# A transformer block with differential attention, mLSTM and routed expert layer

A Trainium2 kernel in Tile, and a series of changes to it. Each change is traced through the code, then its result is given.

The kernel normalises and modulates 512 tokens and keeps the transposed activations in `hpool` as high and low float32r parts. A loop over four `hp` passes then runs two differential-attention heads and two mLSTM heads each, gates them and adds them into `mrg`. TensorE multiplies into the PSUM tags `acc`, `tr` and `sc`, ScalarE and VectorE evacuate them, GpSimd does the rotary step and some elementwise work, and the SP and ACT queues load weights. After the output projection, a product-key router chooses 16 experts per head; 128 tokens gather their expert rows, while the other 384 go through a dense loop over 128 expert groups. Tile inserts the semaphores, and a tag with few slots makes a later tile wait for the release of an earlier one.

## The inputs

The reference program's inputs, by name, type and shape:

~~~text
x: float32 [1, 512, 1024]
c: float32 [1, 1024]
ada_w: float32 [1, 1024, 6144]
ada_b: float32 [1, 6144]
norm1_w: float32 [1, 1024]
norm2_w: float32 [1, 1024]
w_in: float32 [1, 1024, 8208]
conv_w: float32 [1, 4, 1024]
conv_b: float32 [1, 1024]
ml_i_bias: float32 [1, 8]
ml_f_bias: float32 [1, 8]
ml_norm_w: float32 [1, 1024]
lam_q1: float32 [1, 64]
lam_k1: float32 [1, 64]
lam_q2: float32 [1, 64]
lam_k2: float32 [1, 64]
subln_w: float32 [1, 128]
w_out: float32 [1, 1024, 1024]
peer_wq: float32 [1, 1024, 2048]
peer_keys: float32 [1, 8, 2, 128, 128]
peer_u: float32 [1, 16384, 1024]
peer_v: float32 [1, 16384, 1024]
final_norm_w: float32 [1024]
~~~

## The kernel

This version passes the check below.

~~~python
import math
from contextlib import ExitStack
import numpy as np
import concourse.bass as bass
import concourse.tile as tile
from concourse import mybir
from concourse._compat import with_exitstack
F32 = mybir.dt.float32
F32R = mybir.dt.float32r
BF16 = mybir.dt.bfloat16
F16 = mybir.dt.float16
I32 = mybir.dt.int32
U32 = mybir.dt.uint32
AF = mybir.ActivationFunctionType
OP = mybir.AluOpType
AX = mybir.AxisListType
PSUM = bass.MemoryType.PSUM
P = 128
S = 512
D = 1024
KD = D // P
NT = S // P
EPS = 1e-6
NH = 8
KEYS = 128
TOPK = 16
LAM_INIT = 0.8 - 0.6 * math.exp(-0.3 * 0)
BIG = 1.0e30
NEG = -3.0e38
O_QA, O_KA, O_VA, O_QM, O_KM, O_VM, O_OM, O_IP, O_FP, O_GA, O_GM = (
    0, 1024, 2048, 3072, 3584, 4096, 5120, 6144, 6152, 6160, 7184)
PAIRS = [TOPK // (i + 1) for i in range(TOPK)]
NC = sum(PAIRS)
NGA = 24
NGB = 5
QB = 1
@with_exitstack
def block_kernel(ctx: ExitStack, tc: tile.TileContext, a, out, dbg=None):
    nc = tc.nc
    dbg = dbg or {}
    V, A, G, T = nc.vector, nc.scalar, nc.gpsimd, nc.tensor
    ctx.enter_context(nc.allow_non_contiguous_dma("strided weight columns"))
    const = ctx.enter_context(tc.tile_pool(name="const", bufs=1))
    def ctile(shape, dt=F32, name=None):
        return const.tile(shape, dt, name=name)
    def bc(ap, shape):
        return ap.to_broadcast(shape)
    fx = ExitStack()
    fconst = fx.enter_context(tc.tile_pool(name="fconst", bufs=1, side="right"))
    def ftile(shape, dt=F32, name=None):
        return fconst.tile(shape, dt, name=name)
    diff = ftile([P, P], I32, "diff")
    G.iota(diff, pattern=[[1, P]], base=0, channel_multiplier=-1)
    ident = ctile([P, P], F32, "ident")
    V.tensor_scalar(ident, diff, 0.0, None, op0=OP.is_equal)
    identb = ftile([P, P], BF16, "identb")
    V.tensor_copy(identb, ident)
    mask_qk = ftile([P, P], BF16, "mask_qk")
    V.tensor_scalar(mask_qk, diff, 0.0, -BIG, op0=OP.is_gt, op1=OP.mult)
    mask_kq = ftile([P, P], BF16, "mask_kq")
    V.tensor_scalar(mask_kq, diff, 0.0, -BIG, op0=OP.is_lt, op1=OP.mult)
    ones = ftile([P, P], F32, "ones")
    V.memset(ones, 1.0)
    nhalf = ctile([P, 32], F32, "nhalf")
    V.memset(nhalf, -0.5)
    sel2 = ftile([8, 4, 2, 64], F32, "sel2")
    V.tensor_copy(sel2.rearrange("h a b d -> h (a b) d"), bc(ident[0:8, 0:8, None], [8, 8, 64]))
    def load_const(name, shape, src, eng=None):
        t = ftile(shape, F32, name)
        (eng or A).dma_start(t, src)
        return t
    cT = load_const("cT", [P, KD], a["cT"], nc.sync)
    adabT = load_const("adabT", [P, 48], a["adabT"])
    n1w = load_const("n1w", [P, KD], a["n1T"])
    n2w = load_const("n2w", [P, KD], a["n2T"])
    cos_t = load_const("cos_t", [P, NT, 8], a["cos"])
    sin_t = load_const("sin_t", [P, NT, 8], a["sin"])
    convw = load_const("convw", [P, KD, 4], a["convw"])
    convb = load_const("convb", [P, KD], a["convb"])
    ib = load_const("ib", [8, 1], a["ib"])
    fb = load_const("fb", [8, 1], a["fb"])
    lamv = load_const("lamv", [1, 4, 64], a["lamv"])
    subw = ftile([P, P], F32, "subw")
    A.dma_start(subw, a["subln_w"].partition_broadcast(P))
    V.tensor_scalar(subw, subw, 1.0 - LAM_INIT, None, op0=OP.mult)
    gt1 = ftile([P, D], F32, "gt1")
    gt2 = ctile([P, D], F32, "gt2")
    sh2 = ftile([P, KD], F32, "sh2")
    sc2 = ftile([P, KD], F32, "sc2")
    lp = ftile([1, 2, 64], F32, "lp")
    V.tensor_tensor(lp, lamv[:, 0::2, :], lamv[:, 1::2, :], op=OP.mult)
    ls = ftile([1, 2], F32, "ls")
    V.tensor_reduce(ls, lp, axis=AX.X, op=OP.add)
    le = ftile([1, 2], F32, "le")
    A.activation(le, ls, AF.Exp)
    nl = ftile([1, 1], F32, "nl")
    V.tensor_tensor(nl, le[:, 1:2], le[:, 0:1], op=OP.subtract)
    V.tensor_scalar(nl, nl, LAM_INIT, None, op0=OP.subtract)
    cond = ftile([P, KD], F32, "cond")
    A.activation(cond, cT, AF.Silu)
    def rstd(dst, ssq, n, width):
        V.tensor_scalar(dst, ssq, 1.0 / n, EPS, op0=OP.mult, op1=OP.add)
        G.tensor_tensor(dst, dst, nhalf[:, 0:width], op=OP.pow)
    hpool = ctx.enter_context(tc.tile_pool(name="hpool", bufs=1))
    wpool = ctx.enter_context(tc.tile_pool(name="wpool", bufs=1))
    def wtiles(kind, name):
        return (wpool.tile([P, D], F32, tag=f"w_raw{kind}", bufs=2, name=f"raw_{name}"),
                wpool.tile([P, D], F32R, tag=f"w_hi{kind}", bufs=2, name=f"hi_{name}"),
                wpool.tile([P, D], F32R, tag=f"w_lo{kind}", bufs=2, name=f"lo_{name}"))
    dram = ctx.enter_context(tc.tile_pool(name="dram", bufs=1, space=bass.MemoryType.DRAM))
    x1_dram = dram.tile([S, D], F32, name="x1_dram")
    ps_acc = ctx.enter_context(tc.tile_pool(name="ps_acc", bufs=2, space=PSUM))
    def split(hi, lo, src, eng=V):
        A.copy(hi, src)
        eng.tensor_tensor(lo, src, hi.bitcast(F32), op=OP.subtract)
    px = ExitStack()
    ps_tr = px.enter_context(tc.tile_pool(name="ps_tr", bufs=2, space=PSUM))
    ps_sc = px.enter_context(tc.tile_pool(name="ps_sc", bufs=2, space=PSUM))
    def acc_tile(name):
        return ps_acc.tile([P, 512], F32, tag="acc", name=name)
    def tr_tile(name):
        return ps_tr.tile([P, 512], F32, tag="tr", name=name)
    sh1 = ftile([P, KD], F32, "sh1")
    sc1 = ftile([P, KD], F32, "sc1")
    neglam = ftile([P, 1], F32, "neglam")
    mprev = ftile([8, NT + 1], F32, "mprev")
    M = ftile([8, S], F32, "M")
    iw = ftile([8, S], F32, "iw")
    RT = ftile([P, NT, 72], F32, "RT")
    hT_hi = hpool.tile([P, KD, S], F32R, tag="hT_hi", name="hT_hi")
    hT_lo = hpool.tile([P, KD, S], F32R, tag="hT_lo", name="hT_lo")
    w_in = a["w_in"]
    def load_w(src, cols, name, kinds=(0, 1), eng=V):
        parts = [], []
        n = 256 // len(cols)
        for k4 in range(0, KD, 4):
            raw, hi, lo = wtiles(kinds[k4 // 4], f"{name}_{k4}")
            r = raw.rearrange("p (k c) -> p k c", k=4)
            for i, c0 in enumerate(cols):
                nc.sync.dma_start(r[:, :, i * n:(i + 1) * n], src[k4 * P:(k4 + 4) * P, c0:c0 + n].rearrange(
                    "(k p) c -> p k c", p=P))
            split(hi, lo, raw, eng)
            for dst, t_ in zip(parts, (hi, lo)):
                dst.extend(t_[:, k * 256:(k + 1) * 256] for k in range(4))
        return parts
    def mm3(ps, l_hi, l_lo, r_hi, r_lo, start, stop):
        T.matmul(ps, l_hi, r_hi, start=start, stop=False)
        T.matmul(ps, l_hi, r_lo, start=False, stop=False)
        T.matmul(ps, l_lo, r_hi, start=False, stop=stop)
    def proj_tok(w, act_hi, act_lo, name):
        whi, wlo = w
        for t2 in range(NT // 2):
            ps = acc_tile(f"pt_{name}_{t2}").rearrange("p (t c) -> p t c", t=2)
            for u in range(2):
                t = t2 * 2 + u
                for k in range(KD):
                    mm3(ps[:, u], act_hi[:, k, t * P:(t + 1) * P], act_lo[:, k, t * P:(t + 1) * P],
                        whi[k], wlo[k], k == 0, k == KD - 1)
            yield t2, ps
    def proj_tr(w, j, act_hi, act_lo, name):
        whi, wlo = w
        ps = acc_tile(f"pr_{name}_{j}")
        for k in range(KD):
            mm3(ps, whi[k][:, j * P:(j + 1) * P], wlo[k][:, j * P:(j + 1) * P],
                act_hi[:, k], act_lo[:, k], k == 0, k == KD - 1)
        return ps
    def ada_step(acc, w, k):
        if k == 0:
            V.tensor_scalar(acc, w, cond[:, 0:1], None, op0=OP.mult)
        else:
            V.scalar_tensor_tensor(acc, w, cond[:, k:k + 1], acc, op0=OP.mult, op1=OP.add)
    def ada_cols(acc, n, b0, dst):
        ps = tr_tile(f"adac_{b0}")
        for k in range(n):
            T.matmul(ps[:, k:k + 1], acc[:, k * P:(k + 1) * P], ones[:, 0:1], start=True, stop=True)
        V.tensor_tensor(dst, ps[:, 0:n], adabT[:, b0:b0 + n], op=OP.add)
    with tc.tile_pool(name="start", bufs=1, side="right") as sp:
        xts = []
        for t in range(NT):
            xt = sp.tile([P, D], F32, name=f"xt{t}")
            nc.sync.dma_start(xt, a["x"][t * P:(t + 1) * P, :])
            xts.append(xt)
        accs = [sp.tile([P, D], F32, name=f"ada_acc{i}") for i in range(2)]
        for i in range(2):
            for k in range(KD):
                w = sp.tile([P, D], F32, tag="ada_w", bufs=4, name="ada_w")
                nc.sync.dma_start(w, a["ada_w"][k * P:(k + 1) * P, i * D:(i + 1) * D])
                ada_step(accs[i], w, k)
        ssq1 = sp.tile([P, NT], F32, name="ssq1")
        rs1 = sp.tile([P, NT], F32, name="rs1")
        junk = sp.tile([P, D], BF16, name="junk")
        xT = sp.tile([P, KD, S], F32, name="xT")
        for t in range(NT):
            A.activation(junk, xts[t], AF.Square, accum_out=ssq1[:, t:t + 1])
        rstd(rs1, ssq1, D, NT)
        for t in range(NT):
            G.tensor_scalar(xts[t], xts[t], rs1[:, t:t + 1], None, op0=OP.mult)
        for k in range(KD):
            ps = tr_tile("xTp")
            for t in range(NT):
                T.transpose(ps[:, t * P:(t + 1) * P], xts[t][:, k * P:(k + 1) * P], ident)
            A.copy(xT[:, k], ps)
        ada_cols(accs[0], KD, 0, sh1)
        ada_cols(accs[1], KD, 8, sc1)
        V.scalar_tensor_tensor(sc1, sc1, 1.0, n1w, op0=OP.add, op1=OP.mult)
        for k in range(KD):
            V.tensor_scalar(xT[:, k], xT[:, k], sc1[:, k:k + 1], sh1[:, k:k + 1], op0=OP.mult, op1=OP.add)
            split(hT_hi[:, k], hT_lo[:, k], xT[:, k])
        psl = tr_tile("psl")
        T.matmul(psl[:, 0:1], ones[0:1, :], nl, start=True, stop=True)
        V.tensor_copy(neglam, psl[:, 0:1])
        _, g_hi, g_lo = wtiles(0, "gate")
        g_hi, g_lo = [t_.rearrange("p (k c) -> p k c", k=KD) for t_ in (g_hi, g_lo)]
        graw = sp.tile([P, KD, 16], F32, name="graw")
        nc.sync.dma_start(graw, w_in[:, O_IP:O_IP + 16].rearrange("(k p) c -> p k c", p=P))
        G.memset(g_hi.bitcast(F32), 0.0)
        G.memset(g_lo.bitcast(F32), 0.0)
        for j in range(2):
            split(g_hi[:, :, j * 32:j * 32 + 8], g_lo[:, :, j * 32:j * 32 + 8], graw[:, :, j * 8:j * 8 + 8])
        psg = proj_tr([[t_[:, k] for k in range(KD)] for t_ in (g_hi, g_lo)], 0, hT_hi, hT_lo, "gate")
        Gr, lf, an, Fc = [sp.tile([8, S], F32, name=n) for n in ("Gr", "lf", "an", "Fc")]
        A.activation(Gr, psg[0:8, :], AF.Identity, bias=ib)
        A.activation(lf, psg[32:40, :], AF.Identity, bias=fb)
        V.scalar_tensor_tensor(an, lf, -1.0, lf, op0=OP.mult, op1=OP.min)
        A.activation(an, an, AF.Exp)
        V.tensor_scalar(an, an, 1.0, None, op0=OP.add)
        A.activation(an, an, AF.Ln)
        V.scalar_tensor_tensor(lf, lf, 0.0, an, op0=OP.min, op1=OP.subtract)
        R = sp.tile([P, S], F32, name="R")
        G.memset(R, 0.0)
        V.memset(mprev[:, 0:1], 0.0)
        for c in range(NT):
            cs = slice(c * P, (c + 1) * P)
            e = c * P + P - 1
            V.tensor_tensor_scan(Fc[:, cs], ones[0:8, :], lf[:, cs], 0.0, op0=OP.mult, op1=OP.add)
            V.tensor_tensor(Gr[:, cs], Gr[:, cs], Fc[:, cs], op=OP.subtract)
            V.tensor_tensor_scan(M[:, cs], Gr[:, cs], Gr[:, cs], mprev[:, c:c + 1], op0=OP.max, op1=OP.max)
            V.tensor_tensor(mprev[:, c + 1:c + 2], Fc[:, e:e + 1], M[:, e:e + 1], op=OP.add)
            V.tensor_scalar(iw[:, cs], M[:, cs], -1.0, mprev[:, c:c + 1], op0=OP.mult, op1=OP.add)
            V.tensor_scalar(R[32:40, cs], Gr[:, cs], M[:, e:e + 1], None, op0=OP.subtract)
        V.tensor_copy(R[0:8, :], Gr)
        V.tensor_tensor(an, Fc, M, op=OP.add)
        A.activation(iw, iw, AF.Exp)
        A.activation(R[32:40, :], R[32:40, :], AF.Exp)
        A.activation(R[64:72, :], an, AF.Exp, scale=-1.0)
        negM = M
        V.tensor_scalar(negM, M, -1.0, None, op0=OP.mult)
        ps = tr_tile("RTp")
        for c in range(NT):
            T.transpose(ps[:, c * P:c * P + P], R[:, c * P:(c + 1) * P], ident)
        V.tensor_copy(RT, ps.rearrange("p (c r) -> p c r", c=NT)[:, :, 0:72])
    mrgp = fx.enter_context(tc.tile_pool(name="merged", bufs=1))
    mrg = mrgp.tile([P, NT, D], F32, name="mrg")
    lx = ExitStack()
    lp = lx.enter_context(tc.tile_pool(name="mix", bufs=1))
    def ada_late():
        for nm, c0, b0 in (("sh2", 3072, 24), ("sc2", 4096, 32), ("gt1", 2048, 16), ("gt2", 5120, 40)):
            for j in range(2):
                acc = lp.tile([P, 512], F32, tag="ada_acc", bufs=1, name="ada_acc")
                for k in range(KD):
                    w = lp.tile([P, 512], F32, tag="ada_w", bufs=2, name="ada_w")
                    nc.sync.dma_start(w, a["ada_w"][k * P:(k + 1) * P, c0 + j * 512:c0 + (j + 1) * 512])
                    ada_step(acc, w, k)
                    yield
                if nm in ("sh2", "sc2"):
                    ada_cols(acc, 4, b0 + 4 * j, (sh2 if nm == "sh2" else sc2)[:, 4 * j:4 * j + 4])
                else:
                    row = lp.tile([P, 512], F32, tag="ada_w", bufs=2, name="ada_row")[0:1]
                    A.dma_start(row, a["ada_b"][0:1, b0 * P + j * 512:b0 * P + (j + 1) * 512])
                    ps = tr_tile("adar")
                    T.matmul(ps, ones, acc, start=True, stop=False)
                    T.matmul(ps, ones[0:1, :], row, start=False, stop=True)
                    A.copy((gt1 if nm == "gt1" else gt2)[:, j * 512:(j + 1) * 512], ps)
        V.scalar_tensor_tensor(sc2, sc2, 1.0, n2w, op0=OP.add, op1=OP.mult)
    late = ada_late()
    def proj(cols, name):
        w = load_w(w_in, cols, name)
        for t2, ps in proj_tok(w, hT_hi, hT_lo, name):
            yield slice(2 * t2, 2 * t2 + 2), ps
        for _ in range(2):
            next(late, None)
    a_hi = lp.tile([P, NT, S], F32R, name="a_hi")
    a_lo = lp.tile([P, NT, S], F32R, name="a_lo")
    G.memset(a_hi[:, 3, 256:384].bitcast(F32), 0.0)
    G.memset(a_lo[:, 3, 256:384].bitcast(F32), 0.0)
    junk = lp.tile([P, P], BF16, name="junk_s")
    def rope(q):
        v4 = q.rearrange("p t (c d) -> p t c d", d=64)
        x1_, x2_ = v4[:, :, :, 0:8], v4[:, :, :, 8:16]
        sh = [P, NT, 4, 8]
        cb, sb = bc(cos_t[:, :, None, :], sh), bc(sin_t[:, :, None, :], sh)
        r = lp.tile([P, 4] + sh[1:], F32, tag="t2k", bufs=3, name="rope")
        G.tensor_tensor(r[:, 0], x1_, cb, op=OP.mult)
        G.tensor_tensor(r[:, 1], x2_, sb, op=OP.mult)
        G.tensor_tensor(r[:, 2], x2_, cb, op=OP.mult)
        G.tensor_tensor(r[:, 3], x1_, sb, op=OP.mult)
        G.tensor_tensor(x1_, r[:, 0], r[:, 1], op=OP.subtract)
        G.tensor_tensor(x2_, r[:, 2], r[:, 3], op=OP.add)
    def attention(hp, y, ssq):
        q_sb = lp.tile([P, NT, 256], F32, tag="q_sb", bufs=1, name="q_sb")
        k_sb = lp.tile([P, NT, 256], F32, tag="k_sb", bufs=1, name="k_sb")
        v_hi = lp.tile([P, NT, 256], F32R, tag="v_hi", bufs=1, name="v_hi")
        v_lo = lp.tile([P, NT, 256], F32R, tag="v_lo", bufs=1, name="v_lo")
        for ts_, ps in proj((O_QA + hp * 256,), f"q{hp}"):
            A.activation(q_sb[:, ts_], ps, AF.Copy, scale=0.125)
        rope(q_sb)
        for ts_, ps in proj((O_KA + hp * 256,), f"k{hp}"):
            A.copy(k_sb[:, ts_], ps)
        rope(k_sb)
        for ts_, ps in proj((O_VA + hp * 256,), f"v{hp}"):
            split(v_hi[:, ts_], v_lo[:, ts_], ps)
        for u in range(2):
            h = 2 * hp + u
            us = slice(u * P, (u + 1) * P)
            parts = []
            for nm, src in (("q", q_sb), ("k", k_sb)):
                ps = tr_tile(f"{nm}T{h}")
                for t in range(NT):
                    T.transpose(ps[:, t * P:(t + 1) * P], src[:, t, us], ident)
                hi = lp.tile([P, S], F32R, tag=f"{nm}T_hi", bufs=QB, name=f"{nm}T_hi")
                lo = lp.tile([P, S], F32R, tag=f"{nm}T_lo", bufs=QB, name=f"{nm}T_lo")
                split(hi, lo, ps)
                parts += [hi, lo]
            qh, ql, kh, kl = parts
            rinv = lp.tile([P, NT, 2], F32, tag="rinv", bufs=2, name="rinv")
            for t in range(NT):
                n = (t + 1) * P
                sc = ps_sc.tile([P, 2, S], F32, tag="sc", name="sc")
                for c in range(2):
                    r = slice(c * 64, c * 64 + 64)
                    qs = slice(t * P, (t + 1) * P)
                    T.matmul(sc[:, c, 0:n], qh[r, qs], kh[r, 0:n], start=True, stop=False)
                    T.matmul(sc[:, c, 0:n], qh[r, qs], kl[r, 0:n], start=False, stop=False)
                    T.matmul(sc[:, c, 0:n], ql[r, qs], kh[r, 0:n], start=False, stop=False)
                    T.matmul(sc[:, c, n - P:n], identb, mask_qk, start=False, stop=True)
                nmx = lp.tile([P, 2], F32, tag="nmx", bufs=3, name="nmx")
                V.tensor_reduce(nmx, sc[:, :, 0:n], axis=AX.X, op=OP.max, negate=True)
                p = lp.tile([P, 2, S], F32, tag="p", bufs=2, name="p")
                sm = lp.tile([P, 2], F32, tag="sm", bufs=3, name="sm")
                for c in range(2):
                    A.activation(p[:, c, 0:n], sc[:, c, 0:n], AF.Exp, bias=nmx[:, c:c + 1],
                                 accum_out=sm[:, c:c + 1])
                V.reciprocal(rinv[:, t], sm)
                rr = lp.tile([P, 1], F32, tag="rr", bufs=3, name="rr")
                V.scalar_tensor_tensor(rr, sm[:, 0:1], rinv[:, t, 1:2], neglam, op0=OP.mult, op1=OP.mult)
                V.scalar_tensor_tensor(p[:, 0, 0:n], p[:, 1, 0:n], rr, p[:, 0, 0:n], op0=OP.mult, op1=OP.add)
                ps = tr_tile("aTp")
                for kb in range(t + 1):
                    T.transpose(ps[:, kb * P:(kb + 1) * P], p[:, 0, kb * P:(kb + 1) * P], ident)
                split(a_hi[:, 0:t + 1, t * P:(t + 1) * P], a_lo[:, 0:t + 1, t * P:(t + 1) * P],
                      ps[:, 0:n].rearrange("p (k q) -> p k q", q=P))
            po = tr_tile("po")
            for kb in range(NT):
                q0 = min(kb * P, 256)
                mm3(po[:, q0:S], v_hi[:, kb, us], v_lo[:, kb, us], a_hi[:, kb, q0:S], a_lo[:, kb, q0:S],
                    kb == 0, kb == NT - 1)
            oT = lp.tile([P, S], F32, tag="t2k", bufs=3, name="oT")
            A.copy(oT, po)
            pt = tr_tile("pt")
            for t in range(NT):
                T.transpose(pt[:, t * P:(t + 1) * P], oT[:, t * P:(t + 1) * P], ident)
            for t in range(NT):
                V.tensor_scalar(y[:, t, us], pt[:, t * P:(t + 1) * P], rinv[:, t, 0:1], None, op0=OP.mult)
                A.activation(junk, pt[:, t * P:(t + 1) * P], AF.Square, scale=rinv[:, t, 0:1],
                             accum_out=ssq[:, t, u:u + 1])
    def mlstm(hp, y, ssq):
        w = load_w(w_in, (O_QM + hp * P, O_KM + hp * P), f"m{hp}")
        qk = []
        for j in range(2):
            cc = hp + 4 * j
            ps = proj_tr(w, j, hT_hi, hT_lo, f"m{hp}")
            cv = lp.tile([P, S], F32, tag="cv", bufs=2, name="cv")
            V.tensor_scalar(cv, ps, convw[:, cc, 3:4], convb[:, cc:cc + 1], op0=OP.mult, op1=OP.add)
            for s in range(1, 4):
                V.scalar_tensor_tensor(cv[:, s:S], ps[:, 0:S - s], convw[:, cc, 3 - s:4 - s], cv[:, s:S],
                                       op0=OP.mult, op1=OP.add)
            t_ = lp.tile([P, S], F32, tag=f"qk{j}", bufs=1, name=f"qk{j}")
            A.activation(t_, cv, AF.Silu)
            qk.append(t_)
        qT, kT = qk
        vx = lp.tile([P, NT, 2, P + 1], F32, tag="vx", bufs=1, name="vx")
        G.memset(vx[:, :, :, P:P + 1], 1.0)
        for ts_, ps in proj((O_VM + hp * 256,), f"vm{hp}"):
            A.copy(vx[:, ts_, :, 0:P], ps.rearrange("p t (h d) -> p t h d", h=2))
        pb = tr_tile("pb")
        T.matmul(pb, sel2[:, hp].rearrange("h b d -> h (b d)"), iw, start=True, stop=True)
        qs = lp.tile([P, S], F32, tag="t2k", bufs=3, name="qs")
        V.scalar_tensor_tensor(qs, qT, 0.125, pb, op0=OP.mult, op1=OP.mult)
        dec = lp.tile([P, NT], F32, tag="dec", bufs=2, name="dec")
        V.tensor_copy(dec, pb[:, P - 1::P])
        Cs = [None]
        for c in range(NT - 1):
            pk = tr_tile("pk")
            T.transpose(pk[:, 0:P], kT[:, c * P:(c + 1) * P], ident)
            kt = lp.tile([P, 2, 64], F32, tag="kt", bufs=2, name="kt")
            V.tensor_tensor(kt, pk[:, 0:P].rearrange("p (h d) -> p h d", h=2),
                            bc(RT[:, c, 32 + 2 * hp:34 + 2 * hp, None], [P, 2, 64]), op=OP.mult)
            pc = tr_tile("pc")
            T.matmul(pc[:, 0:2 * P + 2], kt.rearrange("p h d -> p (h d)"),
                     vx[:, c].rearrange("p h d -> p (h d)"), start=True, stop=True)
            Cn = lp.tile([P, P + 1], F32, tag=f"C{c}", bufs=1, name=f"C{c}")
            for u in range(2):
                r = slice(u * 64, u * 64 + 64)
                src = pc[r, u * (P + 1):(u + 1) * (P + 1)]
                if c == 0:
                    V.tensor_copy(Cn[r, :], src)
                else:
                    V.scalar_tensor_tensor(Cn[r, :], Cs[c][r, :], dec[r, c:c + 1], src, op0=OP.mult, op1=OP.add)
            Cs.append(Cn)
        for u in range(2):
            h = 2 * hp + u
            r = slice(u * 64, u * 64 + 64)
            us = slice(u * P, (u + 1) * P)
            pw = ps_sc.tile([P, 2, S], F32, tag="sc", name="pw")
            T.matmul(pw[:, 0], bc(ident[0:8, h:h + 1], [8, P]), negM, start=True, stop=False)
            T.matmul(pw[:, 0], identb, bc(mask_kq[:, None, :], [P, NT, P]), start=False, stop=True)
            for c in range(NT):
                cs = slice(c * P, (c + 1) * P)
                T.matmul(pw[:, 1, cs], kT[r, cs], qT[r, cs], start=True, stop=True)
            W = lp.tile([P, S], F32, tag="W", bufs=1, name="W")
            for c in range(NT):
                cs = slice(c * P, (c + 1) * P)
                A.activation(W[:, cs], pw[:, 0, cs], AF.Exp, bias=RT[:, c, h:h + 1])
            V.scalar_tensor_tensor(W, pw[:, 1], 0.125, W, op0=OP.mult, op1=OP.mult)
            pn = ps_sc.tile([P, 4, 256], F32, tag="sc", name="pn")
            for c in range(NT):
                T.matmul(pn[:, c, 0:P + 1], W[:, c * P:(c + 1) * P], vx[:, c, u, :], start=True, stop=(c == 0))
                if c:
                    T.matmul(pn[:, c, 0:P + 1], qs[r, c * P:(c + 1) * P], Cs[c][r, :], start=False, stop=True)
            den = lp.tile([P, NT], F32, tag="den", bufs=2, name="den")
            V.scalar_tensor_tensor(den, pn[:, :, P], -1.0, RT[:, :, 64 + h], op0=OP.mult, op1=OP.max)
            V.tensor_tensor(den, pn[:, :, P], den, op=OP.max)
            V.reciprocal(den, den)
            for c in range(NT):
                V.tensor_scalar(y[:, c, us], pn[:, c, 0:P], den[:, c:c + 1], None, op0=OP.mult)
                A.activation(junk, pn[:, c, 0:P], AF.Square, scale=den[:, c:c + 1], accum_out=ssq[:, c, u:u + 1])
    for hp in range(4):
        js = slice(hp * 256, (hp + 1) * 256)
        y_a = mrg[:, :, js]
        y_m = lp.tile([P, NT, 256], F32, tag="y_m", bufs=1, name="y_m")
        ssq, rs = [lp.tile([P, 2, NT, 2], F32, tag=n, bufs=2, name=n) for n in ("ssq", "rs")]
        attention(hp, y_a, ssq[:, 0])
        mlstm(hp, y_m, ssq[:, 1])
        mw = lp.tile([P, 256], F32, tag="mw", bufs=1, name="mw")
        A.dma_start(mw, a["ml_norm_w"][js].partition_broadcast(P))
        def gate(tag, off, name):
            g = lp.tile([P, NT, 256], F32, tag=tag, bufs=1, name=name)
            for ts_, ps in proj((off + hp * 256,), f"{name}{hp}"):
                A.activation(g[:, ts_], ps, AF.Sigmoid)
            return g
        om = gate("g0", O_OM, "om")
        G.tensor_tensor(om, om, bc(mw[:, None, :], [P, NT, 256]), op=OP.mult)
        gm = gate("g1", O_GM, "gm")
        G.tensor_tensor(gm, gm, om, op=OP.mult)
        ga = gate("g0", O_GA, "ga")
        rstd(rs.rearrange("p a t u -> p (a t u)"), ssq.rearrange("p a t u -> p (a t u)"), P, 4 * NT)
        ga4 = ga.rearrange("p t (h d) -> p (t h) d", d=P)
        G.tensor_tensor(ga4, ga4, bc(subw[:, None, :], [P, 2 * NT, P]), op=OP.mult)
        for t in range(NT):
            for u in range(2):
                us = slice(u * P, (u + 1) * P)
                V.scalar_tensor_tensor(ga[:, t, us], y_a[:, t, us], rs[:, 0, t, u:u + 1], ga[:, t, us],
                                       op0=OP.mult, op1=OP.mult)
                V.scalar_tensor_tensor(gm[:, t, us], y_m[:, t, us], rs[:, 1, t, u:u + 1], gm[:, t, us],
                                       op0=OP.mult, op1=OP.mult)
        V.tensor_tensor(mrg[:, :, js], ga, gm, op=OP.add)
    for _ in late:
        pass
    lx.close()
    ox = ExitStack()
    op_ = ox.enter_context(tc.tile_pool(name="oproj", bufs=1))
    x1 = op_.tile([P, NT, D], F32, name="x1")
    A.dma_start(x1, a["x"].rearrange("(t p) d -> p t d", p=P))
    mT_hi = hpool.tile([P, KD, S], F32R, tag="hT_hi", name="mT_hi")
    mT_lo = hpool.tile([P, KD, S], F32R, tag="hT_lo", name="mT_lo")
    for k in range(KD):
        ps = tr_tile("mTp")
        for t in range(NT):
            T.transpose(ps[:, t * P:(t + 1) * P], mrg[:, t, k * P:(k + 1) * P], ident)
        split(mT_hi[:, k], mT_lo[:, k], ps)
    for j in range(4):
        js = slice(j * 256, (j + 1) * 256)
        w = load_w(a["w_out"], (j * 256,), f"wo{j}", eng=G)
        for t2, ps in proj_tok(w, mT_hi, mT_lo, f"wo{j}"):
            o = op_.tile([P, 2, 256], F32, tag="o_res", bufs=2, name="o_res")
            V.tensor_tensor(o, ps, bc(gt1[:, None, js], [P, 2, 256]), op=OP.mult)
            G.tensor_tensor(x1[:, 2 * t2:2 * t2 + 2, js], x1[:, 2 * t2:2 * t2 + 2, js], o, op=OP.add)
    if "x1" in dbg:
        nc.sync.dma_start(dbg["x1"].rearrange("(t p) d -> p t d", p=P), x1)
    nc.sync.dma_start(x1_dram.rearrange("(t p) d -> p t d", p=P), x1)
    ssq2 = op_.tile([P, NT], F32, name="ssq2")
    rs2 = op_.tile([P, NT], F32, name="rs2")
    junk = op_.tile([P, D], BF16, name="junk_o")
    h2_hi = hpool.tile([P, KD, S], F32R, tag="hT_hi", name="h2_hi")
    h2_lo = hpool.tile([P, KD, S], F32R, tag="hT_lo", name="h2_lo")
    for t in range(NT):
        A.activation(junk, x1[:, t], AF.Square, accum_out=ssq2[:, t:t + 1])
        rstd(rs2[:, t:t + 1], ssq2[:, t:t + 1], D, 1)
        V.tensor_scalar(x1[:, t], x1[:, t], rs2[:, t:t + 1], None, op0=OP.mult)
    for k in range(KD):
        ps = tr_tile("h2p")
        for t in range(NT):
            T.transpose(ps[:, t * P:(t + 1) * P], x1[:, t, k * P:(k + 1) * P], ident)
        f = op_.tile([P, S], F32, tag="f", bufs=2, name="f")
        A.activation(f, ps, AF.Identity, scale=sc2[:, k:k + 1], bias=sh2[:, k:k + 1])
        split(h2_hi[:, k], h2_lo[:, k], f)
    ox.close()
    fx.close()
    GB, DBS = 0, (1, 2, 3)
    XT = P * len(DBS)
    d0 = DBS[0] * P
    TB = 8
    NB = XT // TB
    NR = 16
    GS = 32768.0
    NS = NH * TOPK
    W_dram = dram.tile([NB, P, KEYS, TB], F32, name="W_dram")
    dp = ctx.enter_context(tc.tile_pool(name="dense", bufs=1))
    hrow = dp.tile([P, D], F32, name="hrow")
    idx0 = dp.tile([P, NS], I32, name="idx0")
    gate0 = dp.tile([P, NS], F32, name="gate0")
    rx = ExitStack()
    rp = rx.enter_context(tc.tile_pool(name="routep", bufs=1, side="right"))
    n1T, n2T, ghi, glo = [rp.tile([P, XT, 2], F16, name=n) for n in ("n1T", "n2T", "ghi", "glo")]
    iota_rep = rp.tile([P, TB, KEYS], F16, name="iota_rep")
    jcol = rp.tile([P, KEYS], I32, name="jcol")
    G.iota(jcol, pattern=[[1, KEYS]], base=0, channel_multiplier=0)
    V.tensor_copy(iota_rep, bc(jcol[:, None, :], [P, TB, KEYS]))
    iota_c = rp.tile([P, NC], F32, name="iota_c")
    V.tensor_copy(iota_c, jcol[:, 0:NC])
    vals = [rp.tile([P, 2, NH, TOPK], F32, name=f"vals{t}") for t in range(NT)]
    inds = [rp.tile([P, 2, NH, TOPK], U32, name=f"inds{t}") for t in range(NT)]
    idxf = [rp.tile([P, NH, TOPK], F32, name=f"idxf{t}") for t in range(NT)]
    gates = [rp.tile([P, NH, TOPK], F32, name=f"gates{t}") for t in range(NT)]
    def top16(src, scratch, v, i):
        V.max(v[:, 0:8], src)
        V.max_index(i[:, 0:8], v[:, 0:8], src)
        V.match_replace(scratch, v[:, 0:8], src, NEG)
        V.max(v[:, 8:16], scratch)
        V.max_index(i[:, 8:16], v[:, 8:16], scratch)
    def scores(h):
        w = load_w(a["wq"], (h * 256,), f"wq{h}", (0, 0), G)
        keysT = rp.tile([P, 2, KEYS], F32, tag="keysT", bufs=2, name="keysT")
        nc.sync.dma_start(keysT, a["keysT"][:, 2 * h:2 * h + 2, :])
        for p in range(2):
            ps = proj_tr(w, p, h2_hi, h2_lo, f"wq{h}")
            qt = rp.tile([P, S], F32, tag="qt", bufs=2, name="qt")
            A.copy(qt, ps)
            pk = tr_tile("pkeys")
            for t in range(NT):
                T.matmul(pk[:, t * P:(t + 1) * P], qt[:, t * P:(t + 1) * P], keysT[:, p],
                         start=True, stop=True)
            for t in range(NT):
                scr = rp.tile([P, KEYS], F32, tag="scr", bufs=2, name="scr")
                top16(pk[:, t * P:(t + 1) * P], scr, vals[t][:, p, h], inds[t][:, p, h])
    def select(t, h0, n):
        hs = slice(h0, h0 + n)
        fi = rp.tile([P, 2, n, TOPK], F32, tag="fi", bufs=2, name="fi")
        A.activation(fi[:, 0], inds[t][:, 0, hs], AF.Copy, scale=float(KEYS))
        A.copy(fi[:, 1], inds[t][:, 1, hs])
        cand = rp.tile([P, n, NC], F32, tag="cand", bufs=2, name="cand")
        cidx = rp.tile([P, n, NC], F32, tag="cidx", bufs=2, name="cidx")
        for eng, dst, src in ((V, cand, vals[t][:, :, hs]), (G, cidx, fi)):
            off = 0
            for i in range(8):
                m = PAIRS[i]
                eng.tensor_tensor(dst[:, :, off:off + m], src[:, 1, :, 0:m],
                                bc(src[:, 0, :, i:i + 1], [P, n, m]), op=OP.add)
                off += m
            eng.tensor_tensor(dst[:, :, off:off + 8], src[:, 0, :, 8:16],
                            bc(src[:, 1, :, 0:1], [P, n, 8]), op=OP.add)
        sc = rp.tile([P, n, TOPK], F32, tag="scs", bufs=2, name="scs")
        pos = rp.tile([P, n, TOPK], U32, tag="pos", bufs=2, name="pos")
        for h in range(n):
            scr = rp.tile([P, NC], F32, tag="scr2", bufs=2, name="scr2")
            top16(cand[:, h], scr, sc[:, h], pos[:, h])
        posf = rp.tile([P, n, TOPK], F32, tag="posf", bufs=2, name="posf")
        A.copy(posf, pos)
        for h in range(n):
            oh = rp.tile([P, TOPK, NC], F32, tag="oh", bufs=2, name="oh")
            V.tensor_tensor(oh, bc(posf[:, h, :, None], [P, TOPK, NC]), bc(iota_c[:, None, :], [P, TOPK, NC]),
                            op=OP.is_equal)
            G.tensor_tensor(oh, oh, bc(cidx[:, h, None, :], [P, TOPK, NC]), op=OP.mult)
            V.tensor_reduce(idxf[t][:, h0 + h], oh, axis=AX.X, op=OP.add)
        ex = rp.tile([P, n, TOPK], F32, tag="ex", bufs=2, name="ex")
        V.tensor_tensor(ex, sc, bc(sc[:, :, 0:1], [P, n, TOPK]), op=OP.subtract)
        A.activation(ex, ex, AF.Exp)
        sm = rp.tile([P, n], F32, tag="esm", bufs=2, name="esm")
        V.tensor_reduce(sm, ex, axis=AX.X, op=OP.add)
        V.reciprocal(sm, sm)
        V.tensor_tensor(gates[t][:, hs], ex, bc(sm[:, :, None], [P, n, TOPK]), op=OP.mult)
    def slots(t):
        cs = slice((t - DBS[0]) * P, (t - DBS[0] + 1) * P)
        ps = tr_tile("slots")
        T.transpose(ps[:, 0:P], idxf[t].rearrange("p h k -> p (h k)"), ident)
        T.transpose(ps[:, P:2 * P], gates[t].rearrange("p h k -> p (h k)"), ident)
        ii = rp.tile([P, 3, P], I32, tag="ii", bufs=1, name="ii")
        V.tensor_copy(ii[:, 0], ps[:, 0:P])
        V.tensor_scalar(ii[:, 1], ii[:, 0], 7, None, op0=OP.logical_shift_right)
        V.tensor_scalar(ii[:, 2], ii[:, 0], KEYS - 1, None, op0=OP.bitwise_and)
        pair = [P, P, 2]
        V.tensor_copy(n1T[:, cs], bc(ii[:, 1, :, None], pair))
        V.tensor_copy(n2T[:, cs], bc(ii[:, 2, :, None], pair))
        gp = bc(ps[:, P:2 * P, None], pair)
        V.tensor_scalar(ghi[:, cs], gp, GS, None, op0=OP.mult)
        V.scalar_tensor_tensor(glo[:, cs], gp, GS, ghi[:, cs], op0=OP.mult, op1=OP.subtract)
    def build_w(t):
        sh = [P, TB, KEYS // 2, 2]
        for b in range((t - DBS[0]) * P // TB, (t + 1 - DBS[0]) * P // TB):
            e2, e1, r_hi, r_lo = [rp.tile([P, TB, KEYS], F16, tag=n, bufs=m, name=n)
                                  for n, m in (("e2", 2), ("e1", 1), ("r_hi", 2), ("r_lo", 2))]
            def each(dst, x, y, op):
                V.tensor_tensor(dst.rearrange("p t (n u) -> p t n u", u=2), x.rearrange("p t (n u) -> p t n u", u=2),
                                bc(y[:, b * TB:(b + 1) * TB, None, :], sh), op=op)
            each(e2, iota_rep, n2T, OP.is_equal)
            each(e1, iota_rep, n1T, OP.is_equal)
            each(r_hi, e1, ghi, OP.mult)
            each(r_lo, e1, glo, OP.mult)
            ps = ps_sc.tile([P, TB, KEYS], F32, tag="sc", name="wps")
            for i in range(TB):
                T.matmul(ps[:, i], e2[:, i], r_hi[:, i], start=True, stop=False)
                T.matmul(ps[:, i], e2[:, i], r_lo[:, i], start=False, stop=True)
            st = wpool.tile([P, D], F32, tag="w_raw1", bufs=2, name="st").rearrange("p (n t) -> p n t", t=TB)
            A.activation(st, ps.rearrange("p t n -> p n t"), AF.Copy, scale=1.0 / GS)
            A.dma_start(W_dram[b], st)
    gsl = slice(GB * P, (GB + 1) * P)
    for k4 in range(2):
        hs4 = rp.tile([P, 4, P], F32, tag="qt", bufs=2, name="hs4")
        ks = slice(k4 * 4, k4 * 4 + 4)
        V.tensor_tensor(hs4, h2_hi[:, ks, gsl].bitcast(F32), h2_lo[:, ks, gsl].bitcast(F32), op=OP.add)
        ps = tr_tile("hrow")
        for k in range(4):
            T.transpose(ps[:, k * P:(k + 1) * P], hs4[:, k], ident)
        A.copy(hrow[:, k4 * 512:(k4 + 1) * 512], ps)
    for h in range(4):
        scores(h)
    for t in DBS:
        select(t, 0, 4)
    for h in range(4, 8):
        scores(h)
    for t in DBS:
        select(t, 4, 4)
        slots(t)
        build_w(t)
    select(GB, 0, 4)
    select(GB, 4, 4)
    V.tensor_copy(idx0, idxf[GB].rearrange("p h k -> p (h k)"))
    V.tensor_copy(gate0, gates[GB].rearrange("p h k -> p (h k)"))
    if "idx" in dbg:
        for t in range(NT):
            ii = rp.tile([P, NS], I32, tag="dbg", bufs=1, name="dbg")
            V.tensor_copy(ii, idxf[t].rearrange("p h k -> p (h k)"))
            nc.sync.dma_start(dbg["idx"][t * P:(t + 1) * P, :], ii)
            nc.sync.dma_start(dbg["gate"][t * P:(t + 1) * P, :], gates[t].rearrange("p h k -> p (h k)"))
    rx.close()
    px.close()
    gx = ctx.enter_context(ExitStack())
    gpool = gx.enter_context(tc.tile_pool(name="gather", bufs=1, side="right"))
    ps_y = ctx.enter_context(tc.tile_pool(name="ps_y", bufs=1, space=PSUM))
    ys = [[ps_y.tile([P, 512], F32, name=f"y{d}_{j}") for j in range(2)] for d in range(len(DBS))]
    act = gpool.tile([P, NS], F32, name="act")
    yg = gpool.tile([P, D], F32, name="yg")
    junk2 = gpool.tile([P, D], BF16, name="junk2")
    def gather(src, s):
        t_ = gpool.tile([P, D], F32, tag="g", bufs=NGB, name="gath")
        G.indirect_dma_start(out=t_, out_offset=None, in_=src,
                             in_offset=bass.IndirectOffsetOnAxis(ap=idx0[:, s:s + 1], axis=0))
        return t_
    def gather_u(s):
        u = gather(a["U"], s)
        V.scalar_tensor_tensor(junk2, u, 1.0, hrow, op0=OP.mult, op1=OP.mult, accum_out=act[:, s:s + 1])
        if s == NS - 1:
            A.activation(act, act, AF.Gelu)
            V.tensor_tensor(act, act, gate0, op=OP.mult)
    def gather_v(s):
        v = gather(a["V"], s)
        if s == 0:
            V.tensor_scalar(yg, v, act[:, 0:1], None, op0=OP.mult)
        else:
            V.scalar_tensor_tensor(yg, v, act[:, s:s + 1], yg, op0=OP.mult, op1=OP.add)
    gsteps = [(gather_u, s) for s in range(NS)] + [(gather_v, s) for s in range(NS)]
    h_hi, h_lo = h2_hi[:, :, d0:d0 + XT], h2_lo[:, :, d0:d0 + XT]
    for n1 in range(KEYS):
        raw, hi, lo = wtiles(0, f"U{n1}")
        nc.sync.dma_start(raw, a["UT"][n1])
        A.copy(hi, raw)
        (G if n1 < NGA else V).tensor_tensor(lo, raw, hi.bitcast(F32), op=OP.subtract)
        pace = dp.tile([P, 1], F32, tag="pace", bufs=4, name="pace")
        with tc.issue_after(G.tensor_copy(pace, lo[:, 0:1].bitcast(F32)).ins):
            for f, s in gsteps[2 * n1:2 * n1 + 2]:
                f(s)
        ps = acc_tile("act")[:, 0:XT]
        for k in range(KD):
            ks = slice(k * P, (k + 1) * P)
            T.matmul(ps, hi[:, ks], h_hi[:, k], start=(k == 0), stop=False)
            T.matmul(ps, hi[:, ks], h_lo[:, k], start=False, stop=False)
            T.matmul(ps, lo[:, ks], h_hi[:, k], start=False, stop=(k == KD - 1))
        ga = dp.tile([P, XT], F32, tag="ga", bufs=NGA, name="ga")
        A.activation(ga, ps, AF.Gelu)
        vraw, vhi, vlo = wtiles(1, f"V{n1}")
        nc.sync.dma_start(vraw, a["V"][n1 * P:(n1 + 1) * P, :])
        split(vhi, vlo, vraw)
        if n1 % NR == 0:
            W = gpool.tile([P, NB, NR, TB], F32, tag="W", bufs=2, name="W")
            nc.sync.dma_start(W, W_dram[:, :, n1:n1 + NR, :].rearrange("b p n i -> p b n i"))
        g3 = ga.rearrange("p (b i) -> p b i", i=TB)
        V.tensor_tensor(g3, g3, W[:, :, n1 % NR, :], op=OP.mult)
        ahi = dp.tile([P, XT], F32R, tag="ahi", bufs=2, name="ahi")
        alo = dp.tile([P, XT], F32R, tag="alo", bufs=2, name="alo")
        split(ahi, alo, ga)
        for d in range(len(DBS)):
            tsl = slice(d * P, (d + 1) * P)
            for i, (l, r) in enumerate(((ahi, vhi), (ahi, vlo), (alo, vhi))):
                for j in range(2):
                    T.matmul(ys[d][j], l[:, tsl], r[:, j * 512:(j + 1) * 512],
                             start=(n1 == 0 and i == 0), stop=(n1 == KEYS - 1 and i == 2))
    fw = gpool.tile([P, NB, NR, TB], F32, tag="W", bufs=2, name="fw").rearrange("p b n i -> p (b n i)")[:, 0:D]
    A.dma_start(fw, a["final_norm_w"].partition_broadcast(P))
    ssq3 = gpool.tile([P, NT], F32, name="ssq3")
    rs3 = gpool.tile([P, NT], F32, name="rs3")
    for t in (GB,) + DBS:
        xr = gpool.tile([P, D], F32, tag="g", bufs=NGB, name="xr")
        nc.sync.dma_start(xr, x1_dram[t * P:(t + 1) * P, :])
        y = gpool.tile([P, D], F32, tag="g", bufs=NGB, name="yo")
        for j in range(2):
            js = slice(j * 512, (j + 1) * 512)
            src = yg[:, js] if t == GB else ys[t - DBS[0]][j]
            V.tensor_tensor(y[:, js], src, gt2[:, js], op=OP.mult)
        V.tensor_tensor(y, y, xr, op=OP.add)
        A.activation(junk2, y, AF.Square, accum_out=ssq3[:, t:t + 1])
        rstd(rs3[:, t:t + 1], ssq3[:, t:t + 1], D, 1)
        V.scalar_tensor_tensor(y, y, rs3[:, t:t + 1], fw, op0=OP.mult, op1=OP.mult)
        nc.sync.dma_start(out[t * P:(t + 1) * P, :], y)
def layout(inputs):
    g = {k: np.asarray(v) for k, v in inputs.items()}
    def cols(v, n):
        return v.reshape(n, P).T
    half = 8
    inv = np.float32(500000.0) ** (-np.arange(half, dtype=np.float32) * np.float32(2.0) / np.float32(16))
    ang = np.arange(S, dtype=np.float32)[:, None] * inv.astype(np.float32)[None, :]
    def toks(t):
        return t.astype(np.float32).reshape(NT, P, half).transpose(1, 0, 2)
    d = {
        "x": g["x"][0],
        "cT": cols(g["c"][0], KD),
        "ada_w": g["ada_w"][0],
        "ada_b": g["ada_b"],
        "adabT": cols(g["ada_b"][0], 48),
        "n1T": cols(g["norm1_w"][0], KD),
        "n2T": cols(g["norm2_w"][0], KD),
        "w_in": g["w_in"][0],
        "convw": g["conv_w"][0].reshape(4, KD, P).transpose(2, 1, 0),
        "convb": cols(g["conv_b"][0], KD),
        "ib": g["ml_i_bias"].T,
        "fb": g["ml_f_bias"].T,
        "ml_norm_w": g["ml_norm_w"][0],
        "lamv": np.stack([g["lam_q1"], g["lam_k1"], g["lam_q2"], g["lam_k2"]], 1),
        "subln_w": g["subln_w"][0],
        "w_out": g["w_out"][0],
        "wq": g["peer_wq"][0],
        "keysT": g["peer_keys"][0].reshape(16, KEYS, P).transpose(2, 0, 1),
        "U": g["peer_u"][0],
        "UT": g["peer_u"][0].reshape(KEYS, KEYS, KD, P).transpose(0, 3, 2, 1).reshape(KEYS, P, KD * KEYS),
        "V": g["peer_v"][0],
        "final_norm_w": g["final_norm_w"],
        "cos": toks(np.cos(ang)),
        "sin": toks(np.sin(ang)),
    }
    return {k: np.ascontiguousarray(v) for k, v in d.items()}
def kernel(**inputs):
    import concourse.bacc as bacc
    from concourse.bass_utils import run_bass_kernel_spmd
    arrays = layout(inputs)
    nc = bacc.Bacc("TRN2", target_bir_lowering=False, num_devices=1)
    aps = {n: nc.dram_tensor(n, v.shape, mybir.dt.from_np(v.dtype), kind="ExternalInput").ap()
           for n, v in arrays.items()}
    o = nc.dram_tensor("out", (S, D), F32, kind="ExternalOutput").ap()
    with tile.TileContext(nc, schedule_with_timeline_sim=True) as tc:
        block_kernel(tc, aps, o)
    r = run_bass_kernel_spmd(nc, [arrays], core_ids=[0])
    return r.results[0]["out"].reshape(1, S, D)
~~~

## The check

Each version is built for the chip and then run in the instruction-level simulator with its race detector on. The run must end, and the outputs must be finite and agree with the reference within bounds. A version can fail by a data race (a PSUM bank conflict among them), a semaphore race, a deadlock, NaN or inf, wrong values, a read of memory that it has not written, or a refusal by the build. The simulator fills memory that was never written with NaN and refuses most reads of bytes that still belong to an earlier tile. Tile gives a tile its slot at its first write; tiles of one tag take their slots in the order in which the code first writes them, while other ready work may be reordered; a deadlock over slots is found when the kernel is built.

## Change 1, to the kernel above

~~~diff
--- before.py
+++ after.py
@@ -369,7 +369,7 @@
         for j in range(2):
             cc = hp + 4 * j
             ps = proj_tr(w, j, hT_hi, hT_lo, f"m{hp}")
-            cv = lp.tile([P, S], F32, tag="cv", bufs=2, name="cv")
+            cv = lp.tile([P, S], F32, tag="t2k", bufs=3, name="cv")
             V.tensor_scalar(cv, ps, convw[:, cc, 3:4], convb[:, cc:cc + 1], op0=OP.mult, op1=OP.add)
             for s in range(1, 4):
                 V.scalar_tensor_tensor(cv[:, s:S], ps[:, 0:S - s], convw[:, cc, 3 - s:4 - s], cv[:, s:S],
@@ -441,19 +441,18 @@
         ssq, rs = [lp.tile([P, 2, NT, 2], F32, tag=n, bufs=2, name=n) for n in ("ssq", "rs")]
         attention(hp, y_a, ssq[:, 0])
         mlstm(hp, y_m, ssq[:, 1])
+        gts = []
+        for nm, off in (("om", O_OM), ("gm", O_GM), ("ga", O_GA)):
+            g = lp.tile([P, NT, 256], F32, tag=f"g_{nm}", bufs=1, name=f"g_{nm}")
+            for ts_, ps in proj((off + hp * 256,), f"{nm}{hp}"):
+                A.activation(g[:, ts_], ps, AF.Sigmoid)
+            gts.append(g)
+        om, gm, ga = gts
         mw = lp.tile([P, 256], F32, tag="mw", bufs=1, name="mw")
         A.dma_start(mw, a["ml_norm_w"][js].partition_broadcast(P))
-        def gate(tag, off, name):
-            g = lp.tile([P, NT, 256], F32, tag=tag, bufs=1, name=name)
-            for ts_, ps in proj((off + hp * 256,), f"{name}{hp}"):
-                A.activation(g[:, ts_], ps, AF.Sigmoid)
-            return g
-        om = gate("g0", O_OM, "om")
+        rstd(rs.rearrange("p a t u -> p (a t u)"), ssq.rearrange("p a t u -> p (a t u)"), P, 4 * NT)
         G.tensor_tensor(om, om, bc(mw[:, None, :], [P, NT, 256]), op=OP.mult)
-        gm = gate("g1", O_GM, "gm")
         G.tensor_tensor(gm, gm, om, op=OP.mult)
-        ga = gate("g0", O_GA, "ga")
-        rstd(rs.rearrange("p a t u -> p (a t u)"), ssq.rearrange("p a t u -> p (a t u)"), P, 4 * NT)
         ga4 = ga.rearrange("p t (h d) -> p (t h) d", d=P)
         G.tensor_tensor(ga4, ga4, bc(subw[:, None, :], [P, 2 * NT, P]), op=OP.mult)
         for t in range(NT):
~~~

The change moves `cv` into the three-slot `t2k` tag, gives the gates `om`, `gm` and `ga` their own tags, and computes all three before `mw` and `rstd`. Two things are to be checked: whether each `t2k` tile's last reader can run before a later `cv` or `qs` takes its slot, and whether `mix` with three gate tags fits in the SBUF left by the other open pools.

Each `hp` pass first writes seven `t2k` tiles in this order: `rope` for `q_sb`, `rope` for `k_sb`, `oT` twice, `cv` twice, `qs`. With three slots, a tile needs at most the tiles three or more places earlier gone. The first `cv` needs both ropes' GpSimd reads done. The second needs at most the first `oT` read by its four transposes into `pt`, and `qs` needs at most the second `oT` read likewise. The next pass's ropes need at most both `Silu` reads, and its first `oT` needs at most the `pn` matmuls that read `qs`. All these readers take data from earlier lines, so no wait points forward.

In `mix`, two 2 KiB `cv` slots go and a third 4 KiB gate slot comes, so its total stays at 90.6 KiB. The page "SBUF — State Buffer" of the Trainium skill gives about 208 KiB usable per partition. `const` 4.625, `fconst` 15.9375, `hpool` 32, `wpool` 48 and `merged` 16 leave 91.4. `ssq` is complete before the gates, so the moved `rstd` still reads finished sums.

Verdict: it passes the check.

Result: the version passed the check.

## Change 2, to the kernel above

~~~diff
--- before.py
+++ after.py
@@ -369,7 +369,7 @@
         for j in range(2):
             cc = hp + 4 * j
             ps = proj_tr(w, j, hT_hi, hT_lo, f"m{hp}")
-            cv = lp.tile([P, S], F32, tag="cv", bufs=2, name="cv")
+            cv = lp.tile([P, S], F32, tag="t2k", bufs=3, name="cv")
             V.tensor_scalar(cv, ps, convw[:, cc, 3:4], convb[:, cc:cc + 1], op0=OP.mult, op1=OP.add)
             for s in range(1, 4):
                 V.scalar_tensor_tensor(cv[:, s:S], ps[:, 0:S - s], convw[:, cc, 3 - s:4 - s], cv[:, s:S],
@@ -436,8 +436,7 @@
                 A.activation(junk, pn[:, c, 0:P], AF.Square, scale=den[:, c:c + 1], accum_out=ssq[:, c, u:u + 1])
     for hp in range(4):
         js = slice(hp * 256, (hp + 1) * 256)
-        y_a = mrg[:, :, js]
-        y_m = lp.tile([P, NT, 256], F32, tag="y_m", bufs=1, name="y_m")
+        y_a, y_m = [lp.tile([P, NT, 256], F32, tag=n, bufs=1, name=n) for n in ("y_a", "y_m")]
         ssq, rs = [lp.tile([P, 2, NT, 2], F32, tag=n, bufs=2, name=n) for n in ("ssq", "rs")]
         attention(hp, y_a, ssq[:, 0])
         mlstm(hp, y_m, ssq[:, 1])
~~~

The change moves `cv` into the three-slot `t2k` tag and makes `y_a` a one-slot tile in `mix` instead of a slice of `mrg`. Two things are to be checked: whether `mix` with the added `y_a` and without the `cv` tag fits in SBUF, and whether every read of `y_a` in one `hp` pass can finish before the next pass's `attention` writes that slot.

The two `cv` slots of 2 KiB leave `mix`, and one `y_a` slot of 4 × 256 × 4 bytes, 4 KiB, enters, so the total stays at 90.6 KiB. The other open pools hold 4.625 (`const`), 15.9375 (`fconst`), 32 (`hpool`), 48 (`wpool`) and 16 KiB (`merged`). Of the 208 KiB or so that the Trainium skill's page "SBUF — State Buffer" calls usable, 91.4 remain, and the pool fits. In `t2k`, each `cv` and `qs` waits at most for earlier `rope` and `oT` tiles, and the next pass's ropes and first `oT` wait at most for `cv` and `qs`; every such reader stands above the tile that waits for it.

`attention` writes all of `y_a` through eight `V.tensor_scalar(y[:, t, us], ...)`. Its only readers are the eight `V.scalar_tensor_tensor(ga[:, t, us], y_a[:, t, us], ...)` of the same pass. They need `rs` and `ga`, both produced above them in that pass, so the next pass's first write of the slot waits only on earlier lines. The final add writes `mrg[:, :, js]` whole, 256 columns in each of four passes, so the transposes for `mT_hi` read 1024 written columns.

Verdict: it passes the check.

Result: the version passed the check.

## Change 3, to the kernel above

~~~diff
--- before.py
+++ after.py
@@ -369,7 +369,7 @@
         for j in range(2):
             cc = hp + 4 * j
             ps = proj_tr(w, j, hT_hi, hT_lo, f"m{hp}")
-            cv = lp.tile([P, S], F32, tag="cv", bufs=2, name="cv")
+            cv = lp.tile([P, S], F32, tag="cv", bufs=1, name="cv")
             V.tensor_scalar(cv, ps, convw[:, cc, 3:4], convb[:, cc:cc + 1], op0=OP.mult, op1=OP.add)
             for s in range(1, 4):
                 V.scalar_tensor_tensor(cv[:, s:S], ps[:, 0:S - s], convw[:, cc, 3 - s:4 - s], cv[:, s:S],
~~~

The change reduces the `cv` tag in `mlstm` from two slots to one. Two things are to be checked: whether the `Silu` activation that last reads the first `cv` can run without waiting on the second `cv`, and whether the two `acc` slots of `ps_acc` let the second `proj_tr` result wait while `cv` is still held.

For `j` 0, `V.tensor_scalar` first writes `cv`, three `V.scalar_tensor_tensor` update it, and `A.activation(t_, cv, AF.Silu)` reads it last. That activation also needs the single `qk0` slot, whose previous tile is read by the `qs` computation and the `pw` matmuls of the preceding pass. Nothing in this list touches the second `cv`. Its first write, the `V.tensor_scalar` for `j` 1, therefore waits for a `Silu` that can always run.

Each `proj_tr` issues 8 × 3 = 24 matmuls into one `acc` tile, and `ps_acc` has two slots. The first result is released after the four VectorE instructions that build the first `cv`. The second result takes the other slot and stays there while VectorE waits for `Silu`, which needs no `acc` slot. The next user, the `vm` projection, can take the slot that the first result gave up, so the chain runs forward. `mix` shrinks by 2 KiB against a kernel that already fits.

Verdict: it passes the check.

Result: the version passed the check.

## Change 4, on top of change 2

~~~diff
--- before.py
+++ after.py
@@ -369,7 +369,7 @@
         for j in range(2):
             cc = hp + 4 * j
             ps = proj_tr(w, j, hT_hi, hT_lo, f"m{hp}")
-            cv = lp.tile([P, S], F32, tag="t2k", bufs=3, name="cv")
+            cv = lp.tile([P, S], F32, tag="cv", bufs=2, name="cv")
             V.tensor_scalar(cv, ps, convw[:, cc, 3:4], convb[:, cc:cc + 1], op0=OP.mult, op1=OP.add)
             for s in range(1, 4):
                 V.scalar_tensor_tensor(cv[:, s:S], ps[:, 0:S - s], convw[:, cc, 3 - s:4 - s], cv[:, s:S],
~~~

The change gives `cv` a two-slot tag of its own again, while `y_a` stays a separate tile and `t2k` keeps three slots for the remaining users. Two things are to be checked: whether `mix` with both `y_a` and the `cv` tag fits in the SBUF left by the other open pools, and whether `rope`, `oT` and `qs` release their `t2k` slots in the order of their first writes.

A tag reserves its slots for the life of the pool, and `lx.close()` comes only after all four passes. In KiB per partition, `a_hi` and `a_lo` take 16, `q_sb`, `k_sb`, `v_hi` and `v_lo` 16, the four split transposes 8, `p` 8, the two `ada` tags 6, `t2k` 6, `qk0` and `qk1` 4, `vx` 4, `W` 2, `kt` and `mw` 2, `y_a` and `y_m` 8, `g0` and `g1` 8, `cv` 4. `C0` to `C2` add 1.6, and `junk_s` and the small statistics 1.0, which makes 94.6.

`const`, `fconst`, `hpool`, `wpool` and `merged` hold 4.625 + 15.9375 + 32 + 48 + 16 = 116.5625. The Trainium skill's page "SBUF — State Buffer" gives about 208 usable, so 91.4 remain, 3.2 too few.

In `t2k`, `rope` tiles are read by GpSimd, `oT` by the `pt` transposes and `qs` by the `pn` matmuls, all on lines before the tile that needs the slot. That order is sound, but the pool `mix` cannot be placed and the build stops.

Verdict: the build refuses it.

Result: the version was refused by the build.

~~~text
ValueError: Not enough space for pool "mix" with 94.59375 kb per partition, max_allocated=0 in MemoryType.SB. There was 91.28125 kb per partition left
  Pool allocated at kernel.py:255
  line 778, in kernel: block_kernel(tc, aps, o)
~~~

## Change 5, on top of change 3

~~~diff
--- before.py
+++ after.py
@@ -369,7 +369,7 @@
         for j in range(2):
             cc = hp + 4 * j
             ps = proj_tr(w, j, hT_hi, hT_lo, f"m{hp}")
-            cv = lp.tile([P, S], F32, tag="cv", bufs=1, name="cv")
+            cv = lp.tile([P, S], F32, tag="t2k", bufs=3, name="cv")
             V.tensor_scalar(cv, ps, convw[:, cc, 3:4], convb[:, cc:cc + 1], op0=OP.mult, op1=OP.add)
             for s in range(1, 4):
                 V.scalar_tensor_tensor(cv[:, s:S], ps[:, 0:S - s], convw[:, cc, 3 - s:4 - s], cv[:, s:S],
~~~

The change removes the one-slot `cv` tag and places `cv` in the three-slot `t2k` tag shared with `rope`, `oT` and `qs`. Two things are to be checked: whether the earlier `t2k` tiles can all be released before the two `cv` tiles and `qs` need their slots, and whether each `cv` keeps its slot until its `Silu` activation has read it.

The seven `t2k` tiles of a pass are first written as `rope`, `rope`, `oT`, `oT`, `cv`, `cv`, `qs`. Three slots mean that a tile needs at most those three or more places back released. The fifth, the first `cv`, needs both ropes finished, and their last reader is `G.tensor_tensor(x2_, r[:, 2], r[:, 3], op=OP.add)`. The sixth needs at most the first `oT` read by four transposes into `pt`, and the seventh, `qs`, needs at most the second `oT` read the same way. These readers stand in `rope` and `attention`, before `mlstm` begins, and use nothing that `mlstm` makes.

A `cv` is accessed by one `V.tensor_scalar`, three `V.scalar_tensor_tensor` and the `Silu` activation, and Tile keeps its slot until all five are done. The tiles three places after the two `cv` tiles are the next pass's ropes, so their GpSimd writes wait at most for `Silu` on ScalarE, and that pass's first `oT` waits at most for the `pn` matmuls that read `qs`. `Silu` writes `qk0` or `qk1`, whose old readers belong to the preceding pass. No circle forms, and `mix` becomes 2 KiB smaller than in the version it starts from.

Verdict: it passes the check.

Result: the version passed the check.
